# A change to a kernel

A Trainium2 kernel in raw Bass. Each change is traced through the code before it is run; then its result is given, and at the end why.

## The inputs

From the reference program:

~~~python
D_MODEL = 1024
BATCH = 1
SEQ = 512
DEPTH = 2
N_MIXERS = 2
N_CONV = (DEPTH + 1) // 2
N_ATTN = DEPTH // 2
CONV_WIDTH = 31
N_HEADS = 16
HEAD_DIM = D_MODEL // N_HEADS
BLOCK_Q = 128
PEER_HEADS = 8
PEER_DQ = 256
PEER_DQH = PEER_DQ // 2
N_KEYS = 128
N_EXPERTS = N_KEYS * N_KEYS
PEER_TOPK = 16
PEER_CHUNK = 128
ADA_CHUNKS = 6
EPS = 1e-6
kernel_name = 'hybrid_conv_stickbreak_peer_adaln'
_drawn_inputs = setup_inputs
def setup_inputs(seed: int = 0) -> dict:
    key = jax.random.key(seed)
    ks = jax.random.split(key, 24)
    D = D_MODEL
    n = jax.random.normal
    f = jnp.float32
    inv = D ** -0.5
    return {
        'x': n(ks[0], (BATCH, SEQ, D), f),
        'c': n(ks[1], (BATCH, D), f),
        'ada_w': n(ks[2], (DEPTH, D, ADA_CHUNKS * D), f) * (0.5 * inv),
        'ada_b': n(ks[3], (DEPTH, ADA_CHUNKS * D), f) * 0.01,
        'norm_mix_g': 1.0 + 0.02 * n(ks[4], (DEPTH, D), f),
        'norm_ffn_g': 1.0 + 0.02 * n(ks[5], (DEPTH, D), f),
        'cv_w_in': n(ks[6], (N_CONV, D, 2 * D), f) * inv,
        'cv_b_in': n(ks[7], (N_CONV, 2 * D), f) * 0.01,
        'cv_w_dw': n(ks[8], (N_CONV, CONV_WIDTH, D), f) * CONV_WIDTH ** -0.5,
        'cv_b_dw': n(ks[9], (N_CONV, D), f) * 0.01,
        'cv_ln_g': 1.0 + 0.02 * n(ks[10], (N_CONV, D), f),
        'cv_ln_b': n(ks[11], (N_CONV, D), f) * 0.01,
        'cv_w_out': n(ks[12], (N_CONV, D, D), f) * inv,
        'cv_b_out': n(ks[13], (N_CONV, D), f) * 0.01,
        'sb_w_qkv': n(ks[14], (N_ATTN, D, 3 * N_HEADS * HEAD_DIM), f) * inv,
        'sb_w_o': n(ks[15], (N_ATTN, N_HEADS * HEAD_DIM, D), f) * (N_HEADS * HEAD_DIM) ** -0.5,
        'pk_w_q': n(ks[16], (DEPTH, D, PEER_HEADS * PEER_DQ), f) * inv,
        'pk_keys': n(ks[17], (DEPTH, PEER_HEADS, 2, N_KEYS, PEER_DQH), f) * PEER_DQH ** -0.5,
        'pk_u': n(ks[18], (DEPTH, N_EXPERTS, D), f) * inv,
        'pk_v': n(ks[19], (DEPTH, N_EXPERTS, D), f),
        'final_g': 1.0 + 0.02 * n(ks[20], (D,), f),
    }
def setup_inputs(seed=0):
    import zlib
    import numpy as np
    out = dict(_drawn_inputs(seed))
    spreads = {}
    factors = {'norm_mix_g': 2.736,
     'cv_b_in': 4.221,
     'cv_b_dw': 3.205,
     'cv_ln_g': 2.922,
     'cv_ln_b': 4.126,
     'cv_b_out': 3.014,
     'final_g': 2.939}
    for name, (base, spread) in spreads.items():
        noise = np.random.default_rng([zlib.crc32(name.encode()), seed]).standard_normal(out[name].shape)
        drawn = base * np.exp(spread * noise) if base else spread * noise
        out[name] = __import__('jax').numpy.asarray(drawn.astype(out[name].dtype))
    for name, factor in factors.items():
        out[name] = (out[name] * factor).astype(out[name].dtype)
    return out
~~~

## The kernel

This version passes the check below. Parts that the changes do not touch are left out, as marked.

~~~python
from contextlib import ExitStack, contextmanager
import concourse.bass as bass
from concourse import mybir
F32 = mybir.dt.float32
I32 = mybir.dt.int32
U32 = mybir.dt.uint32
ALU = mybir.AluOpType
ACT = mybir.ActivationFunctionType
AX = mybir.AxisListType
P = 128
D = 1024
SEQ = 512
DEPTH = 2
KB = D // P
TILES = SEQ // P
HALF = 2 * P
WIDTH = 31
HEADS = 16
HD = D // HEADS
PAIRS = HEADS // 2
PH = 8
NK = 128
TOPK = 16
PICKS = PH * TOPK
EPS = 1e-6
LOWEST = -3.0e38
NC = 256
CHUNK = KB * NC
SLOT = CHUNK + 2 * NK
UR = 8
VR = 4
BATCH = 8
BATCHES = PICKS // BATCH
ROUNDS = 2
ROUND = NK // ROUNDS
GROUP = 8
GROUPS = HALF // GROUP
PER_BATCH = ROUND // BATCHES
COLS = {}
_at = 0
for _name, _n in (("c", KB), ("g_mix", DEPTH * KB), ("g_ffn", DEPTH * KB), ("b_in", 2 * KB), ("w_dw", KB * WIDTH),
# ... lines 42 to 44 left out
N_COLS = _at
CHAIN = [("ada", 0, 0, 24),
# ... lines 47 to 51 left out
BASE = {}
# ... lines 53 to 56 left out
ADA_CHUNKS = 24
ADA_KEPT = 20
class Steps:
    def __init__(self, engine, sem, met):
        self.engine, self.sem, self.met, self.count, self.static = engine, sem, met, 0, 0
    def apart(self):
        self.engine.sem_inc(self.met, 1)
    def __call__(self, instruction):
        instruction.then_inc(self.sem, 1)
        self.count = self.count + 1
        self.static += 1
        self.engine.wait_ge(self.sem, self.count)
    def behind(self, instruction):
        instruction.then_inc(self.sem, 1)
        self.engine.wait_ge(self.sem, self.count)
        self.count = self.count + 1
        self.static += 1
    def settle(self):
        self.engine.wait_ge(self.sem, self.count)
    @contextmanager
    def loop(self, times, per):
        base, static = self.count, self.static
        with self.engine.Fori(0, times) as i:
            self.count = i * per + base
            yield i
            assert self.static - static == per, (self.static - static, per)
        self.count, self.static = base + times * per, static + times * per
def build(nc, a, out):
    with ExitStack() as ctx:
        def sb(name, shape, dt=F32):
            return ctx.enter_context(nc.sbuf_tensor(name, shape, dt))
        def ps(name):
            return ctx.enter_context(nc.psum_tensor(name, [P, 512], F32))
        def sem(name):
            return ctx.enter_context(nc.semaphore(name))
# ... lines 92 to 97 left out
        weights = sb("weights", [P, 2, SLOT])
        h_rows = sb("h_rows", [P, 2, D])
        h_t = sb("h_t", [P, KB, HALF])
        scratch = sb("scratch", [P, 2 * D + 10 * NK])
        region = sb("region", [P, ROUND * HALF])
        cols = sb("cols", [P, N_COLS])
        mod_cols = sb("mod_cols", [P, 4, KB])
        c_act = sb("c_act", [P, KB])
# ... lines 106 to 117 left out
        iota_keys = sb("iota_keys", [P, NK])
# ... lines 119 to 140 left out
        rest = [r[:, 2 * NK:4 * NK] for r in rankings]
        cand = [r[:, 4 * NK:6 * NK] for r in rankings]
        onehot = [r[:, 6 * NK:10 * NK].rearrange("p (c i k) -> p c i k", c=2, i=TOPK) for r in rankings]
        y_tmp = scratch[:, 2 * D:2 * D + 512]
        hot2 = scratch[:, 0:2 * GROUP * NK].rearrange("p (s t n) -> p s t n", s=2, t=GROUP)
        hot1 = scratch[:, 2 * GROUP * NK:2 * GROUP * (NK + ROUND)].rearrange("p (s t n) -> p s t n", s=2, t=GROUP)
        y = mod_rows[:, 0:D]
        pick_t = mod_rows[:, D:D + 3 * HALF].rearrange("p (m t) -> p m t", m=3)
        e_act = mod_rows[:, 2 * D:2 * D + 2 * HALF].rearrange("p (s t) -> p s t", s=2)
# ... lines 150 to 156 left out
        PAST = WIDTH - 1
# ... lines 158 to 165 left out
        g_ffn_row = region[:, 2048:3072]
        c_wide = region[:, 3072:4096].rearrange("p (k m) -> p k m", k=KB)
        final_row = region[:, 0:1024]
        gates_t = region[:, :].rearrange("p (i t) -> p i t", t=HALF)
        out_e = [ps(f"out_e{i}") for i in range(4)]
        acc = [ps("acc0"), ps("acc1")]
        mid = [ps("mid0"), ps("mid1")]
        zed = out_e[0:2]
        def col(name, i=None, n=1):
            at, size = COLS[name]
            return cols[:, at:at + size] if i is None else cols[:, bass.ds(i + at, n)]
# ... lines 177 to 182 left out
        root_ready, rstd_ready, xn_ready, xn_t_full, h_t_ready, h_rows_ready = map(
            sem, ("root_ready", "rstd_ready", "xn_ready", "xn_t_full", "h_t_ready", "h_rows_ready"))
# ... lines 185 to 187 left out
        best_ready, exp_ready, picks_ready = map(sem, ("best_ready", "exp_ready", "picks_ready"))
# ... lines 189 to 193 left out
        u_used, v_used = sem("u_used"), sem("v_used")
        dots_ready, gelu_ready, acts_ready, x_peer = map(sem, ("dots_ready", "gelu_ready", "acts_ready", "x_peer"))
        utab_in = [sem(f"utab_in{i}") for i in range(2)]
        vtab_in = [sem(f"vtab_in{i}") for i in range(2)]
        picks_t_full, picks_t_ready, hots_ready, gates_full, gates_ready = map(
            sem, ("picks_t_full", "picks_t_ready", "hots_ready", "gates_full", "gates_ready"))
        e_dots_full, e_gelu_ready, e_act_ready, vtab_used, e_out_full = map(
            sem, ("e_dots_full", "e_gelu_ready", "e_act_ready", "vtab_used", "e_out_full"))
        act_steps, dve_steps, pool_steps = sem("act_steps"), sem("dve_steps"), sem("pool_steps")
        pool_waits_met, dve_waits_met = sem("pool_waits_met"), sem("dve_waits_met")
        out_ready, stored = sem("out_ready"), sem("stored")
        CREDIT = 2
        U_CREDIT, V_CREDIT = BATCH, BATCH
        def acc_done(stage, l, h):
            return CREDIT + BASE[stage, l, h] + {s[:3]: s[3] for s in CHAIN}[stage, l, h]
        def half_no(l, h):
            return 2 * l + h
        def norm_no(l, h, which, tt):
            return (half_no(l, h) * 2 + which) * 2 + tt
        N_NORMS = 4 * 2 * DEPTH
        PK = {(l, h): half_no(l, h) * 8 for l in range(DEPTH) for h in range(2)}
        block = ctx.enter_context(nc.Block())
        def dense_no(l, g, i=0):
            return (l * ROUNDS + g) * ROUND + i
        ORDER = [("ada", 0, 0), ("mix", 0, 0), ("sel", 0, 0), ("mix", 0, 1), ("sel", 0, 1), ("peer", 0),
# ... lines 219 to 228 left out
                def block_in(i, s, first):
                    n = i + dense_no(l, 0)
                    sp.wait_ge(*((scores_full, PK[l, 1] + 7 + s) if first else (e_dots_full, n - 1)))
                    sp.dma_start(weights[:, s, 0:D], a["u_t"][bass.ds(i + l * NK, 1), :, :].rearrange("a p n -> p (a n)")
                                 ).then_inc(utab_in[s], 16)
                    if not first:
                        sp.wait_ge(vtab_used, n - 1)
                    sp.dma_start(weights[:, s, D:2 * D], a["pk_v"][bass.ds((i + l * NK) * NK, NK), :]).then_inc(vtab_in[s], 16)
# ... lines 237 to 246 left out
                def load(i, s, free, value):
                    if free is not None:
                        sp.wait_ge(free, value)
                    sp.dma_start(weights[:, s, 0:width], source[bass.ds(i, 1), :, :].rearrange("a p n -> p (a n)")
                                 ).then_inc(weights_in[s], 16)
                    if stage == "ada":
                        sp.dma_start(bias_row[0:1, s, :], a["ada_b"][l:l + 1, bass.ds(i * NC, NC)]).then_inc(bias_in[s], 16)
# ... lines 254 to 286 left out
        def _(pool):
            steps = Steps(pool, pool_steps, pool_waits_met)
            steps(nc.gpsimd.memset(ident[:, :], 0.0))
            steps(nc.gpsimd.affine_select(out=ident[:, :], in_=ident[:, :], compare_op=ALU.not_equal, fill=1.0,
                                          base=0, pattern=[[-1, P]], channel_multiplier=1))
            steps(nc.gpsimd.memset(keep_past[:, :], 1.0))
            steps(nc.gpsimd.affine_select(out=keep_past[:, :], in_=keep_past[:, :], compare_op=ALU.is_gt, fill=0.0,
                                          base=0, pattern=[[-1, P]], channel_multiplier=1))
            steps(nc.gpsimd.memset(not_past[:, :], 0.0))
            steps(nc.gpsimd.affine_select(out=not_past[:, :], in_=not_past[:, :], compare_op=ALU.is_gt, fill=1.0,
                                          base=0, pattern=[[-1, P]], channel_multiplier=1))
            steps(nc.gpsimd.iota(iota16[:, :], pattern=[[1, TOPK]], base=0, channel_multiplier=0,
                                 allow_small_or_imprecise_dtypes=True))
            steps(nc.gpsimd.memset(ones_mean[:, :], 1.0 / D))
            steps(nc.gpsimd.memset(one_row[:, :], 1.0))
            steps(nc.gpsimd.memset(zero_row[:, :], 0.0))
            steps(nc.gpsimd.iota(iota_keys[:, :], pattern=[[1, NK]], base=0, channel_multiplier=0,
                                 allow_small_or_imprecise_dtypes=True))
            nc.gpsimd.memset(eps_col[:, :], EPS).then_inc(consts_ready, 1)
            pool.sem_inc(u_used, U_CREDIT)
            pool.sem_inc(v_used, V_CREDIT)
            def stage_indices(q, b, par, dst):
                steps(nc.gpsimd.tensor_copy(idx_now[:, dst, par, :], pick_idx[:, q % 2, bass.ds(b * BATCH, BATCH)]))
            def u_row(q, b, par, r):
                pool.wait_ge(u_used, (b + q * BATCHES) * BATCH + (r + 1 + U_CREDIT - UR))
                steps.apart()
                nc.gpsimd.indirect_dma_start(u_rows[:, r, :], None, a["pk_u"], bass.IndirectOffsetOnAxis(
                    ap=idx_now[:, 0, par, r:r + 1], axis=0)).then_inc(u_in[r], 16)
            def v_row(q, b, par, r):
                pool.wait_ge(v_used, (b + q * BATCHES) * BATCH + (r + 1 + V_CREDIT - VR))
                steps.apart()
                nc.gpsimd.indirect_dma_start(v_rows[:, r % VR, :], None, a["pk_v"], bass.IndirectOffsetOnAxis(
                    ap=idx_now[:, 1, par, r:r + 1], axis=0)).then_inc(v_in[r % VR], 16)
            def indices(q, b, par, dst):
                pool.wait_ge(*((u_used, (b + q * BATCHES) * BATCH + (1 + U_CREDIT - BATCH)) if dst == 0 else
                               (v_used, (b + q * BATCHES) * BATCH + (1 + V_CREDIT - BATCH))))
                steps.apart()
                stage_indices(q, b, par, dst)
            def both(q, b, par, last):
                indices(q, b, par, 1)
                if not last:
                    indices(q, b + 1, 1 - par, 0)
                for r in range(BATCH):
                    if not last:
                        u_row(q, b + 1, 1 - par, r)
                    v_row(q, b, par, r)
            for q in range(2 * DEPTH):
                pool.wait_ge(picks_ready, 4 * (q // 2) + q % 2 + 1)
                indices(q, 0, 0, 0) if q else stage_indices(q, 0, 0, 0)
                for r in range(BATCH):
                    u_row(q, 0, 0, r)
                with steps.loop(BATCHES // 2 - 1, 4) as i:
                    for par in range(2):
                        both(q, i * 2 + par, par, False)
                both(q, BATCHES - 2, 0, False)
                both(q, BATCHES - 1, 1, True)
        @block.tensor
        def _(pe):
            pe.sem_inc(acc_free, CREDIT)
# ... lines 346 to 348 left out
            def chunks(stage, l, h, product):
                base = BASE[stage, l, h]
                count = {c[:3]: c[3] for c in CHAIN}[stage, l, h]
                with pe.Fori(0, count // 2) as i:
                    for s in range(2):
                        pe.wait_ge(weights_in[s], i * 16 + (base // 2 + 1) * 16)
                        pe.wait_ge(acc_free, i * 2 + (base + s + 1))
                        product(s, i).then_inc(acc_full, 1)
            def by_token(lhs):
                def product(s, i):
                    for tt in range(2):
                        for k in range(KB):
                            last = nc.tensor.matmul(acc[s][:, tt * NC:(tt + 1) * NC], lhs(k, tt),
                                                    weights[:, s, k * NC:(k + 1) * NC], start=k == 0, stop=k == KB - 1)
                    return last
                return product
            def by_channel(s, i):
                for c in range(2):
                    for k in range(KB):
                        last = nc.tensor.matmul(acc[s][:, c * HALF:(c + 1) * HALF],
                                                weights[:, s, k * NC + c * P:k * NC + (c + 1) * P], h_t[:, k, :],
                                                start=k == 0, stop=k == KB - 1)
                return last
            def norm(l, h, which):
                for tt in range(2):
                    n = norm_no(l, h, which, tt)
                    pe.wait_ge(xn_ready, n + 1)
                    if n:
                        pe.wait_ge(h_t_ready, n)
                    for g in range(2):
                        for j in range(4):
                            k = 4 * g + j
                            last = nc.tensor.transpose(mid[g][:, j * P:(j + 1) * P], xn[:, k * P:(k + 1) * P], ident[:, :])
                        last.then_inc(xn_t_full, 1)
            def ada(l):
                pe.wait_ge(c_wide_ready, l + 1)
                def product(s, i):
                    for k in range(KB):
                        nc.tensor.matmul(acc[s][:, 0:NC], c_wide[:, k, :], weights[:, s, k * NC:(k + 1) * NC],
                                         start=k == 0, stop=False)
                    pe.wait_ge(bias_in[s], i * 16 + (l * ADA_CHUNKS // 2 + 1) * 16)
                    return nc.tensor.matmul(acc[s][:, 0:NC], one_row[0:1, :], bias_row[0:1, s, :], start=False, stop=True)
# ... lines 391 to 426 left out
                def keys_seen(tt):
                    return (2 * h + tt + 1) * P
                def logits(head, tt):
                    p, e = head // 2, head % 2
                    unit = (h * HEADS + head) * 2 + tt
                    if unit >= 2:
                        pe.wait_ge(sigs_ready, unit - 1)
                    nc.tensor.matmul(zed[tt][:, 0:keys_seen(tt)], q_t[e * HD:(e + 1) * HD, p, tt * P:(tt + 1) * P],
                                     keys_t[e * HD:(e + 1) * HD, p, 0:keys_seen(tt)], start=True, stop=True
                                     ).then_inc(z_full, 1)
# ... lines 437 to 464 left out
                def score(s, i):
                    n = i + PK[l, h]
                    pe.wait_ge(acc_free, i + (base + CREDIT + 1))
                    pe.wait_ge(scores_ready, n + 1)
                    for tt in range(2):
                        for c in range(2):
                            at = tt * 2 * NK + c * NK
                            last = nc.tensor.matmul(mid[s][:, at:at + NK], qs[:, s, c * HALF + tt * P:c * HALF + (tt + 1) * P],
                                                    weights[:, s, CHUNK + c * NK:CHUNK + (c + 1) * NK], start=True, stop=True)
                    last.then_inc(scores_full, 1)
                def project(i, s):
                    pe.wait_ge(weights_in[s], i * 16 + (base // 2 + 1) * 16)
                    pe.wait_ge(acc_free, i * 2 + (base + s + 1))
                    by_channel(s, i).then_inc(acc_full, 1)
# ... lines 479 to 489 left out
            def peer(l):
                pe.wait_ge(picks_ready, 4 * (l + 1))
                for m in range(3):
                    for tt in range(2):
                        src = pick_key[:, tt, m, :] if m < 2 else pick_gate[:, 1, tt, :]
                        at = m * HALF + tt * P
                        last = nc.tensor.transpose(mid[at // 512][:, at % 512:at % 512 + P], src, ident[:, :])
                last.then_inc(picks_t_full, 1)
                pe.wait_ge(picks_t_ready, l + 1)
                for c in range(4):
                    nc.tensor.matmul(out_e[c][:, :], zero_row[0:1, :], zero_row[0:1, 0:1].to_broadcast([1, 512]), start=True, stop=False)
                for g in range(ROUNDS):
                    with pe.Fori(0, GROUPS // 2) as i:
                        for s in range(2):
                            n = i * 2 + ((l * ROUNDS + g) * GROUPS + s)
                            pe.wait_ge(hots_ready, n + 1)
                            pe.wait_ge(gates_ready, n + 1)
                            for t in range(GROUP):
                                last = nc.tensor.matmul(mid[s][:, t * ROUND:(t + 1) * ROUND], hot2[:, s, t, :], hot1[:, s, t, :],
                                                        start=True, stop=True)
                            last.then_inc(gates_full, 1)
                    def u_block(pair, s):
                        pe.wait_ge(utab_in[s], pair * 16 + (dense_no(l, g) // 2 + 1) * 16)
                        n = pair * 2 + (dense_no(l, g) + s)
                        if type(n) is not int or n >= 2:
                            pe.wait_ge(e_gelu_ready, n - 1)
                        for k in range(KB):
                            last = nc.tensor.matmul(acc[s][:, 0:HALF], weights[:, s, k * P:(k + 1) * P], h_t[:, k, :],
                                                    start=k == 0, stop=k == KB - 1)
                        last.then_inc(e_dots_full, 1)
                    def v_block(pair, s):
                        pe.wait_ge(vtab_in[s], pair * 16 + (dense_no(l, g) // 2 + 1) * 16)
                        pe.wait_ge(e_act_ready, pair * 2 + (dense_no(l, g) + s + 1))
                        for tt in range(2):
                            for c in range(2):
                                last = nc.tensor.matmul(out_e[2 * tt + c][:, :], e_act[:, s, tt * P:(tt + 1) * P],
                                                        weights[:, s, D + c * 512:D + (c + 1) * 512], start=False, stop=False)
                        last.then_inc(vtab_used, 1)
                    u_block(0, 0)
                    with pe.Fori(0, ROUND // 2 - 1) as pair:
                        u_block(pair, 1)
                        v_block(pair, 0)
                        u_block(pair + 1, 0)
                        v_block(pair, 1)
                    u_block(ROUND // 2 - 1, 1)
                    v_block(ROUND // 2 - 1, 0)
                    v_block(ROUND // 2 - 1, 1)
                for c in range(4):
                    last = nc.tensor.matmul(out_e[c][:, :], zero_row[0:1, :], zero_row[0:1, 0:1].to_broadcast([1, 512]), start=False, stop=True)
                last.then_inc(e_out_full, 1)
# ... lines 540 to 551 left out
        def _(act):
# ... lines 553 to 556 left out
            def tile_norm(n, t):
                steps(nc.scalar.activation(xn[:, :], x[:, t, :], ACT.Square, accum_out=sumsq[:, :]))
                nc.scalar.activation(root[:, :], sumsq[:, :], ACT.Sqrt, scale=1.0 / D, bias=eps_col[:, :]).then_inc(root_ready, 1)
                act.wait_ge(rstd_ready, n + 1)
                nc.scalar.activation(xn[:, :], x[:, t, :], ACT.Copy, scale=rstd[:, :]).then_inc(xn_ready, 1)
            def norm(l, h, which):
                if which:
# ... lines 564 to 569 left out
                for tt in range(2):
# ... lines 571 to 573 left out
                    if rows_made:
                        act.wait_ge(h_rows_ready, rows_made)
                    tile_norm(n, t)
                    for g in range(2):
# ... lines 578 to 599 left out
            def attention(h):
# ... lines 601 to 614 left out
                def sigmoids(head, tt):
                    unit = (head + h * HEADS) * 2 + tt
                    n = (2 * h + tt + 1) * P
                    act.wait_ge(z_full, unit + 1)
                    nc.scalar.activation(stay[:, tt, 0:n], zed[tt][:, 0:n], ACT.Sigmoid, scale=-HD ** -0.5)
                    nc.scalar.activation(beta[:, tt, 0:n], zed[tt][:, 0:n], ACT.Sigmoid, scale=HD ** -0.5).then_inc(sigs_ready, 1)
                def head_out(head, p, e, more):
                    for tt in range(2):
                        n = (2 * h + tt + 1) * P
                        act.wait_ge(a_t_full, (head + h * HEADS) * 2 + (tt + 1))
                        nc.scalar.activation(a_t[:, e, 0:n // P, tt * P:(tt + 1) * P],
                                             acc[tt][:, 0:n].rearrange("p (j q) -> p j q", q=P), ACT.Copy).then_inc(a_t_ready, 1)
                        if more:
                            sigmoids(head + 1, tt)
                    act.wait_ge(o_full, head + (h * HEADS + 1))
                    nc.scalar.activation(q_t[e * HD:(e + 1) * HD, bass.ds(p, 1), :],
                                         mid[e][e * HD:(e + 1) * HD, 0:HALF].unsqueeze(1), ACT.Copy).then_inc(o_ready, 1)
                for tt in range(2):
                    sigmoids(0, tt)
# ... lines 634 to 638 left out
            def select(l, h):
                base = BASE["pk", l, h]
                if half_no(l, h):
                    act.wait_ge(picks_ready, 2 * half_no(l, h))
                def take_q(i, s):
                    act.wait_ge(acc_full, i + (base + 1))
                    nc.scalar.activation(qs[:, s, :], acc[s][:, :], ACT.Copy).then_inc(acc_free, 1)
                def take_scores(i, s):
                    act.wait_ge(scores_full, i + (PK[l, h] + 1))
                    nc.scalar.activation(scores[:, :, bass.ds(i * (2 * NK), 2 * NK)],
                                         mid[s][:, :].rearrange("p (t n) -> p t n", t=2), ACT.Copy).then_inc(scores_ready, 1)
                take_q(0, 0)
                with act.Fori(0, 3) as i:
# ... lines 652 to 658 left out
                for tt in range(2):
                    j = 2 * half_no(l, h) + tt
                    act.wait_ge(best_ready, j + 1)
                    nc.scalar.activation(pick_gate[:, h, tt, :], pick_gate[:, h, tt, :], ACT.Exp).then_inc(exp_ready, 1)
            def row_gelu(q, b):
                act.wait_ge(dots_ready, b + (q * BATCHES + 1))
                at = bass.ds(b * BATCH, BATCH)
                nc.scalar.activation(acts[:, at], dots[:, at], ACT.Gelu).then_inc(gelu_ready, 1)
            def peer(l):
                act.wait_ge(picks_t_full, l + 1)
                nc.scalar.activation(pick_t[:, 0:2, :].rearrange("p m t -> p (m t)"), mid[0][:, :], ACT.Copy)
                nc.scalar.activation(pick_t[:, 2, :], mid[1][:, 0:HALF], ACT.Copy).then_inc(picks_t_ready, 1)
                for g in range(ROUNDS):
                    q = 2 * l + g
                    with act.Fori(0, GROUPS // 2) as i:
                        for s in range(2):
                            act.wait_ge(gates_full, i * 2 + ((l * ROUNDS + g) * GROUPS + s + 1))
                            nc.scalar.activation(gates_t[:, :, bass.ds(i * (2 * GROUP) + s * GROUP, GROUP)],
                                                 mid[s][:, :].rearrange("p (t i) -> p i t", t=GROUP), ACT.Copy).then_inc(gates_ready, 1)
                    row_gelu(q, 0)
                    def four(b, last):
                        for n in range(PER_BATCH):
                            act.wait_ge(e_dots_full, b * PER_BATCH + (dense_no(l, g) + n + 1))
                            nc.scalar.activation(e_act[:, n % 2, :], acc[n % 2][:, 0:HALF], ACT.Gelu).then_inc(e_gelu_ready, 1)
                        if not last:
                            row_gelu(q, b + 1)
                    with act.Fori(0, BATCHES - 1) as b:
                        four(b, False)
                    four(BATCHES - 1, True)
            def final():
                for t in range(TILES):
                    act.wait_ge(x_peer, 2 * TILES)
                    if t:
                        act.wait_ge(out_ready, t)
                    tile_norm(N_NORMS + t, t)
# ... lines 694 to 705 left out
        def _(dve):
# ... lines 707 to 711 left out
            def reciprocal_root(n):
                dve.wait_ge(root_ready, n + 1)
                nc.vector.reciprocal(rstd[:, :], root[:, :]).then_inc(rstd_ready, 1)
            def ada(l):
                if l == 0:
                    dve.wait_ge(c_silu_ready, 1)
                nc.vector.tensor_copy(c_wide, c_act[:, :].unsqueeze(2).to_broadcast([P, KB, P])).then_inc(c_wide_ready, 1)
                if l:
                    dve.wait_ge(h_t_ready, norm_no(0, 1, 1, 1) + 1)
                base = BASE["ada", l, 0]
                for first, count, rows in ((0, 8, region[:, 0:2 * D]), (8, 12, mod_rows[:, :]), (20, 4, g2_row[:, :])):
                    with dve.Fori(0, count // 2) as i:
                        for s in range(2):
                            dve.wait_ge(acc_full, i * 2 + (base + first + s + 1))
                            nc.vector.tensor_copy(rows[:, bass.ds(i * (2 * NC) + s * NC, NC)], acc[s][:, 0:NC]).then_inc(acc_free, 1)
                dve.wait_ge(cols_full, l + 1)
                dve.wait_ge(acc_free, acc_done("ada", l, 0))
# ... lines 729 to 740 left out
            def norm(l, h, which):
                for tt in range(2):
                    n = norm_no(l, h, which, tt)
                    reciprocal_root(n)
                    if which and h == 0:
                        dve.wait_ge(xn_ready, n + 1)
                        steps(tt_op(h_rows[:, tt, :], xn[:, :], sc2_row, ALU.mult))
                        tt_op(h_rows[:, tt, :], h_rows[:, tt, :], sh2_row, ALU.add).then_inc(h_rows_ready, 1)
            def residual(l, h):
                base = BASE["out", l, h]
                with steps.loop(2, 2) as i:
                    for s in range(2):
                        dve.wait_ge(acc_full, i * 2 + (base + s + 1))
                        at = bass.ds(i * (2 * NC) + s * NC, NC)
                        both = y_tmp[:, :].rearrange("p (t n) -> p t n", t=2)
                        steps(tt_op(both, acc[s][:, :].rearrange("p (t n) -> p t n", t=2),
                                    g1_row[:, at].unsqueeze(1).to_broadcast([P, 2, NC]), ALU.mult))
                        to = x[:, 2 * h:2 * h + 2, at]
                        tt_op(to, to, both, ALU.add).then_inc(acc_free, 1)
                        dve.wait_ge(acc_free, i * 2 + (base + CREDIT + s + 1))
# ... lines 761 to 817 left out
            def select(l, h):
# ... lines 819 to 822 left out
                    def both(step, *at):
                        for tt in range(2):
                            steps.behind(step(tt, *at))
                    def both_apart(step, *at):
                        for tt in range(2):
                            steps.apart()
                            steps.behind(step(tt, *at))
# ... lines 830 to 870 left out
                for tt in range(2):
# ... lines 872 to 878 left out
                    tt_op(gates, gates, gate_inv[:, :].unsqueeze(2).to_broadcast([P, PH, TOPK]), ALU.mult
                          ).then_inc(picks_ready, 1)
            def u_dot(q, b, r):
                dve.wait_ge(u_in[r], (b + q * BATCHES) * 16 + 16)
                stt_op(out=u_rows[:, r, :], in0=u_rows[:, r, :], scalar=1.0, in1=h_rows[:, q % 2, :], op0=ALU.mult, op1=ALU.mult,
                       accum_out=dots[:, bass.ds(b * BATCH + r, 1)]).then_inc(u_used, 1)
            def dots_done(q, b):
                dve.wait_ge(u_used, (b + q * BATCHES) * BATCH + (BATCH + U_CREDIT))
                dve.sem_inc(dots_ready, 1)
            def weigh(q, b):
                dve.wait_ge(gelu_ready, b + (q * BATCHES + 1))
                at = bass.ds(b * BATCH, BATCH)
                tt_op(acts[:, at], acts[:, at], pick_gate[:, 0, q % 2, at], ALU.mult).then_inc(acts_ready, 1)
                dve.wait_ge(acts_ready, b + (q * BATCHES + 1))
            def v_add(q, b, r):
                n = (b + q * BATCHES) * BATCH + r
                dve.wait_ge(v_in[r % VR], (b + q * BATCHES) * (16 * BATCH // VR) + 16 * (r // VR + 1))
                dve.wait_ge(v_used, n + V_CREDIT)
                stt_op(out=y[:, :], in0=v_rows[:, r % VR, :], scalar=acts[:, bass.ds(b * BATCH + r, 1)], in1=y[:, :],
                       op0=ALU.mult, op1=ALU.add).then_inc(v_used, 1)
            def add_peer(source, t, c):
                half = slice(c * 512, (c + 1) * 512)
                steps(tt_op(y_tmp[:, :], source, g2_row[:, half], ALU.mult))
                steps(tt_op(x[:, t, half], x[:, t, half], y_tmp[:, :], ALU.add))
            def peer(l):
                dve.wait_ge(picks_t_ready, l + 1)
                for g in range(ROUNDS):
                    q = 2 * l + g
                    with steps.loop(GROUPS // 2, 2) as i:
                        for s in range(2):
                            n = i * 2 + ((l * ROUNDS + g) * GROUPS + s)
                            dve.wait_ge(gates_ready, n + 1)
                            for t in range(GROUP):
                                token = i * (2 * GROUP) + (s * GROUP + t)
                                ts_op(hot2[:, s, t, :], iota_keys[:, :], pick_t[:, 1, bass.ds(token, 1)],
                                      pick_t[:, 2, bass.ds(token, 1)], ALU.is_equal, ALU.mult)
                            wide = [P, GROUP, ROUND]
                            steps(tt_op(hot1[:, s, :, :], iota_keys[:, g * ROUND:(g + 1) * ROUND].unsqueeze(1).to_broadcast(wide),
                                        pick_t[:, 0, bass.ds(i * (2 * GROUP) + s * GROUP, GROUP)].unsqueeze(2).to_broadcast(wide),
                                        ALU.is_equal))
                            dve.sem_inc(hots_ready, 1)
                    dve.wait_ge(gates_ready, (l * ROUNDS + g + 1) * GROUPS + CREDIT)
                    dve.wait_ge(h_rows_ready, q + 1)
                    steps(nc.vector.memset(y[:, :], 0.0))
                    for r in range(BATCH):
                        u_dot(q, 0, r)
                    dots_done(q, 0)
                    def four(b, last):
                        weigh(q, b)
                        for n in range(PER_BATCH):
                            at = b * PER_BATCH + n
                            dve.wait_ge(e_gelu_ready, at + (dense_no(l, g) + 1))
                            tt_op(e_act[:, n % 2, :], e_act[:, n % 2, :],
                                  region[:, bass.ds(b * (PER_BATCH * HALF) + n * HALF, HALF)], ALU.mult).then_inc(e_act_ready, 1)
                            for r in range(n * BATCH // PER_BATCH, (n + 1) * BATCH // PER_BATCH):
                                if not last:
                                    u_dot(q, b + 1, r)
                                v_add(q, b, r)
                        if not last:
                            dots_done(q, b + 1)
                    with dve.Fori(0, BATCHES - 1) as b:
                        four(b, False)
                    four(BATCHES - 1, True)
                    dve.wait_ge(v_used, (q + 1) * PICKS + V_CREDIT)
                    for c in range(2):
                        add_peer(y[:, c * 512:(c + 1) * 512], g, c)
                dve.wait_ge(e_out_full, l + 1)
                for tt in range(2):
                    for c in range(2):
                        add_peer(out_e[2 * tt + c][:, :], 2 + tt, c)
                dve.sem_inc(x_peer, 4)
            def final():
                dve.wait_ge(final_in, 16)
                for t in range(TILES):
                    reciprocal_root(N_NORMS + t)
                    dve.wait_ge(xn_ready, N_NORMS + t + 1)
                    tt_op(x[:, t, :], xn[:, :], final_row, ALU.mult).then_inc(out_ready, 1)
            for what, *at in ORDER:
                if what == "ada":
# ... lines 958 to 968 left out
def kernel(**inputs):
# ... lines 970 to 973 left out
    def chunked(w):
        n = w.shape[1]
        return np.ascontiguousarray(w.reshape(KB, P, n // NC, NC).transpose(2, 1, 0, 3)).reshape(n // NC, P, CHUNK)
    def column(v):
        return v.reshape(-1, P).T
# ... lines 979 to 996 left out
    for name, array in arrays.items():
        array = np.ascontiguousarray(array)
        feeds[f"in_{name}"] = array
        aps[name] = nc.dram_tensor(f"in_{name}", array.shape, mybir.dt.from_np(array.dtype), kind="ExternalInput").ap()
    out = nc.dram_tensor("out", (SEQ, D), F32, kind="ExternalOutput").ap()
# ... lines 1002 to 1005 left out
~~~

## The check

Each version is built for the chip and then run in the instruction-level simulator with its race detector on. The run must end, and the outputs must be finite and agree with the reference within bounds. A version can fail by a data race, a semaphore race, a deadlock, NaN or inf, wrong values, a read of memory that it has not written, or a refusal by the build. The simulator fills memory that was never written with NaN and refuses most reads of bytes that still belong to an earlier tile.

## Change 1, to the kernel above

~~~diff
--- before.py
+++ after.py
@@ -31,11 +31,11 @@
 VR = 4
 BATCH = 8
 BATCHES = PICKS // BATCH
-ROUNDS = 2
+ROUNDS = 4
 ROUND = NK // ROUNDS
-GROUP = 8
-GROUPS = HALF // GROUP
-PER_BATCH = ROUND // BATCHES
+GROUPS = ROUND
+GROUP = HALF // GROUPS
+PER_BATCH = NK // (2 * BATCHES)
 COLS = {}
 _at = 0
 for _name, _n in (("c", KB), ("g_mix", DEPTH * KB), ("g_ffn", DEPTH * KB), ("b_in", 2 * KB), ("w_dw", KB * WIDTH),
@@ -99,7 +99,7 @@
         h_rows = sb("h_rows", [P, 2, D])
         h_t = sb("h_t", [P, KB, HALF])
         scratch = sb("scratch", [P, 2 * D + 10 * NK])
-        region = sb("region", [P, ROUND * HALF])
+        region = sb("region", [P, 2 * ROUND * HALF])
         cols = sb("cols", [P, N_COLS])
         mod_cols = sb("mod_cols", [P, 4, KB])
         c_act = sb("c_act", [P, KB])
@@ -141,7 +141,7 @@
         rest = [r[:, 2 * NK:4 * NK] for r in rankings]
         cand = [r[:, 4 * NK:6 * NK] for r in rankings]
         onehot = [r[:, 6 * NK:10 * NK].rearrange("p (c i k) -> p c i k", c=2, i=TOPK) for r in rankings]
-        y_tmp = scratch[:, 2 * D:2 * D + 512]
+        y_tmp = scratch[:, 2 * D + 512:3 * D]
         hot2 = scratch[:, 0:2 * GROUP * NK].rearrange("p (s t n) -> p s t n", s=2, t=GROUP)
         hot1 = scratch[:, 2 * GROUP * NK:2 * GROUP * (NK + ROUND)].rearrange("p (s t n) -> p s t n", s=2, t=GROUP)
         y = mod_rows[:, 0:D]
@@ -166,7 +166,7 @@
         g_ffn_row = region[:, 2048:3072]
         c_wide = region[:, 3072:4096].rearrange("p (k m) -> p k m", k=KB)
         final_row = region[:, 0:1024]
-        gates_t = region[:, :].rearrange("p (i t) -> p i t", t=HALF)
+        gates_t = region[:, :].rearrange("p (g i t) -> p g i t", g=2, t=HALF)
         out_e = [ps(f"out_e{i}") for i in range(4)]
         acc = [ps("acc0"), ps("acc1")]
         mid = [ps("mid0"), ps("mid1")]
@@ -322,24 +322,25 @@
                                (v_used, (b + q * BATCHES) * BATCH + (1 + V_CREDIT - BATCH))))
                 steps.apart()
                 stage_indices(q, b, par, dst)
-            def both(q, b, par, last):
+            def both(q, b, par, after):
                 indices(q, b, par, 1)
-                if not last:
-                    indices(q, b + 1, 1 - par, 0)
+                if after:
+                    indices(*after, 1 - par, 0)
                 for r in range(BATCH):
-                    if not last:
-                        u_row(q, b + 1, 1 - par, r)
+                    if after:
+                        u_row(*after, 1 - par, r)
                     v_row(q, b, par, r)
             for q in range(2 * DEPTH):
-                pool.wait_ge(picks_ready, 4 * (q // 2) + q % 2 + 1)
-                indices(q, 0, 0, 0) if q else stage_indices(q, 0, 0, 0)
-                for r in range(BATCH):
-                    u_row(q, 0, 0, r)
+                if q % 2 == 0:
+                    pool.wait_ge(picks_ready, 2 * q + 2)
+                    indices(q, 0, 0, 0) if q else stage_indices(q, 0, 0, 0)
+                    for r in range(BATCH):
+                        u_row(q, 0, 0, r)
                 with steps.loop(BATCHES // 2 - 1, 4) as i:
                     for par in range(2):
-                        both(q, i * 2 + par, par, False)
-                both(q, BATCHES - 2, 0, False)
-                both(q, BATCHES - 1, 1, True)
+                        both(q, i * 2 + par, par, (q, i * 2 + (par + 1)))
+                both(q, BATCHES - 2, 0, (q, BATCHES - 1))
+                both(q, BATCHES - 1, 1, (q + 1, 0) if q % 2 == 0 else None)
         @block.tensor
         def _(pe):
             pe.sem_inc(acc_free, CREDIT)
@@ -498,42 +499,47 @@
                 pe.wait_ge(picks_t_ready, l + 1)
                 for c in range(4):
                     nc.tensor.matmul(out_e[c][:, :], zero_row[0:1, :], zero_row[0:1, 0:1].to_broadcast([1, 512]), start=True, stop=False)
-                for g in range(ROUNDS):
-                    with pe.Fori(0, GROUPS // 2) as i:
-                        for s in range(2):
-                            n = i * 2 + ((l * ROUNDS + g) * GROUPS + s)
-                            pe.wait_ge(hots_ready, n + 1)
-                            pe.wait_ge(gates_ready, n + 1)
-                            for t in range(GROUP):
-                                last = nc.tensor.matmul(mid[s][:, t * ROUND:(t + 1) * ROUND], hot2[:, s, t, :], hot1[:, s, t, :],
-                                                        start=True, stop=True)
-                            last.then_inc(gates_full, 1)
-                    def u_block(pair, s):
-                        pe.wait_ge(utab_in[s], pair * 16 + (dense_no(l, g) // 2 + 1) * 16)
-                        n = pair * 2 + (dense_no(l, g) + s)
-                        if type(n) is not int or n >= 2:
-                            pe.wait_ge(e_gelu_ready, n - 1)
-                        for k in range(KB):
-                            last = nc.tensor.matmul(acc[s][:, 0:HALF], weights[:, s, k * P:(k + 1) * P], h_t[:, k, :],
-                                                    start=k == 0, stop=k == KB - 1)
-                        last.then_inc(e_dots_full, 1)
-                    def v_block(pair, s):
-                        pe.wait_ge(vtab_in[s], pair * 16 + (dense_no(l, g) // 2 + 1) * 16)
-                        pe.wait_ge(e_act_ready, pair * 2 + (dense_no(l, g) + s + 1))
-                        for tt in range(2):
-                            for c in range(2):
-                                last = nc.tensor.matmul(out_e[2 * tt + c][:, :], e_act[:, s, tt * P:(tt + 1) * P],
-                                                        weights[:, s, D + c * 512:D + (c + 1) * 512], start=False, stop=False)
-                        last.then_inc(vtab_used, 1)
-                    u_block(0, 0)
-                    with pe.Fori(0, ROUND // 2 - 1) as pair:
-                        u_block(pair, 1)
-                        v_block(pair, 0)
-                        u_block(pair + 1, 0)
-                        v_block(pair, 1)
-                    u_block(ROUND // 2 - 1, 1)
-                    v_block(ROUND // 2 - 1, 0)
-                    v_block(ROUND // 2 - 1, 1)
+                def gates_group(i, s):
+                    n = i * 2 + (l * ROUNDS * GROUPS + s)
+                    pe.wait_ge(hots_ready, n + 1)
+                    pe.wait_ge(gates_ready, n + 1)
+                    for t in range(GROUP):
+                        last = nc.tensor.matmul(mid[s][:, t * ROUND:(t + 1) * ROUND], hot2[:, s, t, :], hot1[:, s, t, :],
+                                                start=True, stop=True)
+                    last.then_inc(gates_full, 1)
+                def u_block(pair, s):
+                    pe.wait_ge(utab_in[s], pair * 16 + (dense_no(l, 0) // 2 + 1) * 16)
+                    n = pair * 2 + (dense_no(l, 0) + s)
+                    if type(n) is not int or n >= 2:
+                        pe.wait_ge(e_gelu_ready, n - 1)
+                    for k in range(KB):
+                        last = nc.tensor.matmul(acc[s][:, 0:HALF], weights[:, s, k * P:(k + 1) * P], h_t[:, k, :],
+                                                start=k == 0, stop=k == KB - 1)
+                    last.then_inc(e_dots_full, 1)
+                def v_block(pair, s):
+                    pe.wait_ge(vtab_in[s], pair * 16 + (dense_no(l, 0) // 2 + 1) * 16)
+                    pe.wait_ge(e_act_ready, pair * 2 + (dense_no(l, 0) + s + 1))
+                    for tt in range(2):
+                        for c in range(2):
+                            last = nc.tensor.matmul(out_e[2 * tt + c][:, :], e_act[:, s, tt * P:(tt + 1) * P],
+                                                    weights[:, s, D + c * 512:D + (c + 1) * 512], start=False, stop=False)
+                    last.then_inc(vtab_used, 1)
+                with pe.Fori(0, GROUPS // 2) as i:
+                    for s in range(2):
+                        gates_group(i, s)
+                u_block(0, 0)
+                with pe.Fori(0, (ROUNDS - 1) * ROUND // 2) as pair:
+                    for s in range(2):
+                        u_block(pair + s, 1 - s)
+                        gates_group(pair + GROUPS // 2, s)
+                        v_block(pair, s)
+                with pe.Fori((ROUNDS - 1) * ROUND // 2, NK // 2 - 1) as pair:
+                    for s in range(2):
+                        u_block(pair + s, 1 - s)
+                        v_block(pair, s)
+                u_block(NK // 2 - 1, 1)
+                v_block(NK // 2 - 1, 0)
+                v_block(NK // 2 - 1, 1)
                 for c in range(4):
                     last = nc.tensor.matmul(out_e[c][:, :], zero_row[0:1, :], zero_row[0:1, 0:1].to_broadcast([1, 512]), start=False, stop=True)
                 last.then_inc(e_out_full, 1)
@@ -668,23 +674,36 @@
                 act.wait_ge(picks_t_full, l + 1)
                 nc.scalar.activation(pick_t[:, 0:2, :].rearrange("p m t -> p (m t)"), mid[0][:, :], ACT.Copy)
                 nc.scalar.activation(pick_t[:, 2, :], mid[1][:, 0:HALF], ACT.Copy).then_inc(picks_t_ready, 1)
+                def take_gates(g, i, s):
+                    act.wait_ge(gates_full, i * 2 + ((l * ROUNDS + g) * GROUPS + s + 1))
+                    nc.scalar.activation(gates_t[:, g % 2, :, bass.ds(i * (2 * GROUP) + s * GROUP, GROUP)],
+                                         mid[s][:, 0:GROUP * ROUND].rearrange("p (t i) -> p i t", t=GROUP), ACT.Copy
+                                         ).then_inc(gates_ready, 1)
+                with act.Fori(0, GROUPS // 2) as i:
+                    for s in range(2):
+                        take_gates(0, i, s)
+                row_gelu(2 * l, 0)
                 for g in range(ROUNDS):
-                    q = 2 * l + g
-                    with act.Fori(0, GROUPS // 2) as i:
-                        for s in range(2):
-                            act.wait_ge(gates_full, i * 2 + ((l * ROUNDS + g) * GROUPS + s + 1))
-                            nc.scalar.activation(gates_t[:, :, bass.ds(i * (2 * GROUP) + s * GROUP, GROUP)],
-                                                 mid[s][:, :].rearrange("p (t i) -> p i t", t=GROUP), ACT.Copy).then_inc(gates_ready, 1)
-                    row_gelu(q, 0)
-                    def four(b, last):
+                    q, first = 2 * l + g // 2, g % 2 * (BATCHES // 2)
+                    if g:
+                        act.wait_ge(e_act_ready, dense_no(l, g))
+                    def blocks(b):
                         for n in range(PER_BATCH):
                             act.wait_ge(e_dots_full, b * PER_BATCH + (dense_no(l, g) + n + 1))
                             nc.scalar.activation(e_act[:, n % 2, :], acc[n % 2][:, 0:HALF], ACT.Gelu).then_inc(e_gelu_ready, 1)
-                        if not last:
+                            if g + 1 < ROUNDS:
+                                take_gates(g + 1, b * (PER_BATCH // 2) + n // 2, n % 2)
+                    if g % 2 == 0:
+                        with act.Fori(0, BATCHES // 2) as b:
+                            blocks(b)
                             row_gelu(q, b + 1)
-                    with act.Fori(0, BATCHES - 1) as b:
-                        four(b, False)
-                    four(BATCHES - 1, True)
+                    else:
+                        with act.Fori(0, BATCHES // 2 - 1) as b:
+                            blocks(b)
+                            row_gelu(q, b + (first + 1))
+                        blocks(BATCHES // 2 - 1)
+                        if q % 2 == 0:
+                            row_gelu(q + 1, 0)
             def final():
                 for t in range(TILES):
                     act.wait_ge(x_peer, 2 * TILES)
@@ -902,46 +921,55 @@
                 steps(tt_op(x[:, t, half], x[:, t, half], y_tmp[:, :], ALU.add))
             def peer(l):
                 dve.wait_ge(picks_t_ready, l + 1)
+                def hots(g, i, s):
+                    dve.wait_ge(gates_ready, i * 2 + ((l * ROUNDS + g) * GROUPS + s + 1))
+                    for t in range(GROUP):
+                        token = i * (2 * GROUP) + (s * GROUP + t)
+                        ts_op(hot2[:, s, t, :], iota_keys[:, :], pick_t[:, 1, bass.ds(token, 1)],
+                              pick_t[:, 2, bass.ds(token, 1)], ALU.is_equal, ALU.mult)
+                    wide = [P, GROUP, ROUND]
+                    steps(tt_op(hot1[:, s, :, :], iota_keys[:, g * ROUND:(g + 1) * ROUND].unsqueeze(1).to_broadcast(wide),
+                                pick_t[:, 0, bass.ds(i * (2 * GROUP) + s * GROUP, GROUP)].unsqueeze(2).to_broadcast(wide),
+                                ALU.is_equal))
+                    dve.sem_inc(hots_ready, 1)
+                with steps.loop(GROUPS // 2, 2) as i:
+                    for s in range(2):
+                        hots(0, i, s)
+                dve.wait_ge(h_rows_ready, 2 * l + 2)
+                for r in range(BATCH):
+                    u_dot(2 * l, 0, r)
+                dots_done(2 * l, 0)
                 for g in range(ROUNDS):
-                    q = 2 * l + g
-                    with steps.loop(GROUPS // 2, 2) as i:
-                        for s in range(2):
-                            n = i * 2 + ((l * ROUNDS + g) * GROUPS + s)
-                            dve.wait_ge(gates_ready, n + 1)
-                            for t in range(GROUP):
-                                token = i * (2 * GROUP) + (s * GROUP + t)
-                                ts_op(hot2[:, s, t, :], iota_keys[:, :], pick_t[:, 1, bass.ds(token, 1)],
-                                      pick_t[:, 2, bass.ds(token, 1)], ALU.is_equal, ALU.mult)
-                            wide = [P, GROUP, ROUND]
-                            steps(tt_op(hot1[:, s, :, :], iota_keys[:, g * ROUND:(g + 1) * ROUND].unsqueeze(1).to_broadcast(wide),
-                                        pick_t[:, 0, bass.ds(i * (2 * GROUP) + s * GROUP, GROUP)].unsqueeze(2).to_broadcast(wide),
-                                        ALU.is_equal))
-                            dve.sem_inc(hots_ready, 1)
+                    q, first = 2 * l + g // 2, g % 2 * (BATCHES // 2)
+                    if g % 2 == 0:
+                        steps(nc.vector.memset(y[:, :], 0.0))
                     dve.wait_ge(gates_ready, (l * ROUNDS + g + 1) * GROUPS + CREDIT)
-                    dve.wait_ge(h_rows_ready, q + 1)
-                    steps(nc.vector.memset(y[:, :], 0.0))
-                    for r in range(BATCH):
-                        u_dot(q, 0, r)
-                    dots_done(q, 0)
-                    def four(b, last):
-                        weigh(q, b)
+                    def four(b, after):
+                        weigh(q, b + first)
                         for n in range(PER_BATCH):
-                            at = b * PER_BATCH + n
-                            dve.wait_ge(e_gelu_ready, at + (dense_no(l, g) + 1))
+                            dve.wait_ge(e_gelu_ready, b * PER_BATCH + (dense_no(l, g) + n + 1))
                             tt_op(e_act[:, n % 2, :], e_act[:, n % 2, :],
-                                  region[:, bass.ds(b * (PER_BATCH * HALF) + n * HALF, HALF)], ALU.mult).then_inc(e_act_ready, 1)
+                                  region[:, bass.ds(b * (PER_BATCH * HALF) + (g % 2 * ROUND + n) * HALF, HALF)], ALU.mult
+                                  ).then_inc(e_act_ready, 1)
+                            if g + 1 < ROUNDS:
+                                hots(g + 1, b * (PER_BATCH // 2) + n // 2, n % 2)
                             for r in range(n * BATCH // PER_BATCH, (n + 1) * BATCH // PER_BATCH):
-                                if not last:
-                                    u_dot(q, b + 1, r)
-                                v_add(q, b, r)
-                        if not last:
-                            dots_done(q, b + 1)
-                    with dve.Fori(0, BATCHES - 1) as b:
-                        four(b, False)
-                    four(BATCHES - 1, True)
-                    dve.wait_ge(v_used, (q + 1) * PICKS + V_CREDIT)
-                    for c in range(2):
-                        add_peer(y[:, c * 512:(c + 1) * 512], g, c)
+                                if after:
+                                    u_dot(*after, r)
+                                v_add(q, b + first, r)
+                        if after:
+                            dots_done(*after)
+                    per = PER_BATCH if g + 1 < ROUNDS else 0
+                    if g % 2 == 0:
+                        with steps.loop(BATCHES // 2, per) as b:
+                            four(b, (q, b + 1))
+                    else:
+                        with steps.loop(BATCHES // 2 - 1, per) as b:
+                            four(b, (q, b + (first + 1)))
+                        four(BATCHES // 2 - 1, (q + 1, 0) if q % 2 == 0 else None)
+                        dve.wait_ge(v_used, (q + 1) * PICKS + V_CREDIT)
+                        for c in range(2):
+                            add_peer(y[:, c * 512:(c + 1) * 512], q % 2, c)
                 dve.wait_ge(e_out_full, l + 1)
                 for tt in range(2):
                     for c in range(2):
~~~

### Trace

1. Hunks in order.
- Constants: `ROUNDS` 2→4, so `ROUND`=32, `GROUPS`=32, `GROUP`=8, `PER_BATCH`=128/32=4.
- `region` becomes `2 * ROUND * HALF`.
- `y_tmp` moves to `scratch[:, 2560:3072]`.
- `gates_t` gains a half index g.
- Pool: `both` takes `after`; the q=odd start is folded into the end of q=even.
- PE: one block pipeline over NK, with `gates_group` inside it (mid, hots_ready, gates_ready, gates_full).
- ACT: `take_gates` for round g+1 between gelus, and a new wait on e_act_ready.
- DVE: `hots` for round g+1 inside `four`; memset of y every second round; u_dots cross from q to q+1.

2. Sizes. region is 2·32·256=16384 columns, as 64·256 was. hot2 is columns 0:2048. hot1 ends at 16·(128+32)=2560, so it is 2048:2560, and 2·8·32=512 fits the rearrange. The new y_tmp starts at 2560 and ends at 3072, inside scratch's 3328. mid receives 8·32=256 columns, which `mid[s][:, 0:GROUP * ROUND]` reads. Every size agrees.

3. Does moved y_tmp meet live data? In peer, hots of round 2 are written in g=1, while `add_peer(y...)` follows at the end of g=1; the columns are disjoint from hot1. In `residual` the new columns may share with the rankings or the attention buffers, whose definitions are left out (conv, attention, rank). The y_tmp writes shown are DVE steps with a wait after each. The shown lines give no conflict; this remains the unseen part.

4. PE counts. The prologue runs groups n=0..31. Loop pair=0: u1, group 32, v0; u2, group 33, v1. Pair=20: u41, group 72, v40; u42, group 73, v41. Pair=47: u95, group 126, v94; u96, group 127, v95. The second loop runs pair 48..62, ending u126, v125; then u127, v126, v127. That gives 128 blocks and 128 groups, and `dense_no(1,0)`=128 continues the counts. `l * ROUNDS * GROUPS` is 128 too.

5. e_act slot reuse: ACT writes e_act[m%2] after e_dots_full m+1. Does that cover v(m-2)? The order is v(m-2), u(m): for m=2 it is u1, g32, v0, u2. The Trainium skill's TensorE page says matmuls complete in program order, so u(m)'s increment implies v(m-2) has read. acc[s] is protected by `pe.wait_ge(e_gelu_ready, n - 1)`: u(m) needs gelu m-2.

6. Group buffers. PE group n waits hots_ready n+1 and gates_ready n+1; with the credit of 2 that gate needs take n-2, so mid[n%2] has been read out. DVE `hots(g+1, 2b+n//2, n%2)` makes group 32(g+1)+4b+n = m+32 and waits gates_ready m+33, meaning take m+30 is finished and PE has finished with that hot slot. ACT takes m+32 after gelu m. The indices agree across the three engines.

7. Can the cross-engine order lock? Block m: ACT gelu m needs u(m). ACT take m+32 needs PE group m+32, which stands behind u(m+1) (needs gelu m-1, done) and behind hots m+32. DVE issues those after multiplying block m, which needs only gelu m. PE then waits for e_act m, already posted. DVE block m+1 needs gelu m+1, which ACT reaches after the take. No cycle in the first trip.
At a round edge, m=31: take 63 completes, then ACT row_gelu(q,8) needs dots_ready from DVE's `four(7)`, whose u_dots and v_adds wait only on gathers. DVE then waits gates_ready 64+2, met by take 63. ACT waits e_act_ready 32, met by multiply 31. No cycle there either.

8. gates_t halves. In g=1, takes for round 2 write half 0, last read in round 0. `act.wait_ge(e_act_ready, dense_no(l, g))` asks for 32, so all 32 multiplies have completed. For g=2 it asks 64, and takes for round 3 write half 1. In g=0 of l=1 half 1 is written after the layer 0 values are complete; earlier uses of region end before select's picks, and the earlier code wrote all of region in its own prologue. DVE reads `b*1024 + (g%2*32+n)*256`, row 4b+n of the half, which is the row that `"p (t i) -> p i t"` writes. hot1 compares with iota_keys[g*32...], and block m=32g+4b+n is the same key.

9. Batch arithmetic. Round 0: weigh(q,0..7), u_dots for 1..8. Round 1: weigh(q,8..15), u_dots 9..15, then `(q + 1, 0)`. Rounds 2 and 3 repeat, ending in None. ACT row_gelu: 0, then 1..8, 9..15, then (q+1,0), and the same. dots_ready increments once per batch in that order. dots[0:8] is rewritten after weigh(q,0) waited on gelu. acts[0:8] is rewritten by ACT after the v_adds of batch 0, whose completion DVE saw through v_used before dots_ready was raised. That order holds.

10. Pool. q=0 waits picks_ready 2, q=2 waits 6: both tiles of h=0, needed because batch (q+1,0) is now staged early. `both(q,15,1,(q+1,0))` stages idx_now parity 0, and q+1 begins at par 0. u_row(q+1,0,r) waits u_used 128(q+1)+r+1, i.e. u_dot (q,15,r) finished; DVE issues that in the batch-14 `four`. v_row(q,15,r) needs v_add 4 back, which DVE reaches in the same interleave. The loop has two indices per `both`, four per trip, matching `steps.loop(..., 4)`. h_rows for tile 1 is covered by `h_rows_ready, 2 * l + 2`.

11. y and steps. memset at g=0 and g=2 is a waited step. Before g=2, v_used (q+1)*PICKS+credit and the waited add_peer precede it. `steps.loop(BATCHES // 2, per)` has four hots per trip, PER_BATCH=4; for g=3 per is 0 and no hots run, so the assertion sees 0. The expression `i * 0 + base` is not consumed there. add_peer's tile is q%2, once per q.

12. Operands and the rest. Hots run on DVE over SBUF, takes are ACT PSUM reads into SBUF, all full partitions and fp32. `Fori(48, 63)` uses a nonzero start and the body uses pair directly. SP's `block_in` counts from dense_no(l,0), unchanged; its loops are partly left out (tables). e_act_ready's only incrementer is DVE, so the new ACT wait adds no second source.

13. Weighing: no printed line yields a fault. The riskiest new access is ACT's write of gates_t for round g+1 while DVE reads round g; it is closed by `act.wait_ge(e_act_ready, dense_no(l, g))` with the halves apart. The remaining doubt is moved y_tmp against left-out buffers. The forecast is that the version passes.

Verdict before the run: it passes the check (chance of passing: 84 in 100).

### Result

The version passed the check.

## Why change 1 passed

A near version failed with a data race:

~~~text
RaceCondition: Single-core race (core 0)
WRITE(scratch) without proper synchronization with prior op READ(scratch) which is PE instruction #2591, but this WRITE is only synchronized with PE instructions through #2578.
Prior Instruction I-3219 :  PE Matmult wait:S[gates_ready]>=R[PE_tmp_3215] out=[dt.float32@mid1_set:[[512, 128], [1, 32]]] in=[dt.float32@scratch_set+2304:[[3328, 128], [1, 32]], dt.float32@scratch_set+1024:[[3328, 128], [1, 128]]] start_tensor_calc=True stop_tensor_calc=True tile_size=(128, 128) tile_position=(0, 0) 
[cut]
~~~

From that version to this one:

~~~diff
--- before.py
+++ after.py
@@ -142,5 +142,5 @@
         cand = [r[:, 4 * NK:6 * NK] for r in rankings]
         onehot = [r[:, 6 * NK:10 * NK].rearrange("p (c i k) -> p c i k", c=2, i=TOPK) for r in rankings]
-        y_tmp = scratch[:, 2 * D:2 * D + 512]
+        y_tmp = scratch[:, 2 * D + 512:3 * D]
         hot2 = scratch[:, 0:2 * GROUP * NK].rearrange("p (s t n) -> p s t n", s=2, t=GROUP)
         hot1 = scratch[:, 2 * GROUP * NK:2 * GROUP * (NK + ROUND)].rearrange("p (s t n) -> p s t n", s=2, t=GROUP)
~~~

The easiest place to break is the end of round 1. DVE has issued `hots(g + 1, ...)` for groups 64 to 95 and then runs `add_peer`, which writes `y_tmp`. The last take it waited for through `gates_ready` in that round was take 93 (`gates_ready` 96 before `hots` 95). Its wait for gelu 63 also covers PE's group 94, because ACT issues that gelu after take 94, so PE may still be reading `hot1` for the last group, 95. The wait that covers all of round 2, `dve.wait_ge(gates_ready, (l * ROUNDS + g + 1) * GROUPS + CREDIT)`, comes only in the next round.

The line that keeps it right is `y_tmp = scratch[:, 2 * D + 512:3 * D]`, columns 2560 to 3071. `hot1` ends at 2·8·(128+32) = 2560, so the two are disjoint. The near version had `y_tmp` at 2048 to 2559, exactly on `hot1`.

Its message names a PE matmul into mid1 that reads scratch+2304, which is `hot1` with s=1, t=0 (2048+256), and scratch+1024, which is `hot2` with s=1. The writer is not named; it is likely the first product in `add_peer`. The rule comes from the message: a write needs synchronization with the earlier PE read. In the passing kernel before the change, no later group had been started at `add_peer`, and the wait for that round's takes stood ahead of it.

On a chip. No chip run of this version is shown, and a pass in the simulator leaves that open.

The trace in hindsight. Step 3 decided it, with the bounds from step 2: round 2 hots are written in g=1, `add_peer` follows, and "the columns are disjoint from hot1". It did not say that the wait on the round's takes now stands after `add_peer`, and step 13 named `gates_t` as the riskiest access, where the near run shows `scratch`.

Step 7 is false in "whose u_dots and v_adds wait only on gathers": `v_add` also has `dve.wait_ge(v_used, n + V_CREDIT)`, met by DVE's own earlier adds, so the conclusion stands.

Step 3 left open `y_tmp` against left-out buffers; the pass settles it for this simulator run. Step 12 left SP's loops partly unseen; the run ended.

To carry over. When work for the next round is started inside the current one, list every scratch view that is written at the round's end and check its column range against the operands PE may still be reading, since the wait that used to finish them now comes later.
